# A change to a kernel

A Trainium2 kernel in Tile. Each change is traced through the code before it is run; then its result is given, and at the end why.

## The inputs

From the reference program:

~~~python
D_MODEL = 1024
BATCH = 1
SEQ = 512
DEPTH = 1
N_POOL_GROUPS = 4
POOL_GROUP_DIM = 128
POOL_WIDTH = N_POOL_GROUPS * POOL_GROUP_DIM
POOL_WINDOWS = (2, 4, 8, 16)
ATT_HEADS = 4
ATT_QK_DIM = 64
ATT_V_DIM = 2 * ATT_QK_DIM
ATT_QK_WIDTH = ATT_HEADS * 2 * ATT_QK_DIM
ATT_WIDTH = ATT_HEADS * ATT_V_DIM
Q_BLOCK = 128
REC_HEADS = 4
REC_K_DIM = 128
REC_V_DIM = 128
REC_K_WIDTH = REC_HEADS * REC_K_DIM
REC_WIDTH = REC_HEADS * REC_V_DIM
REC_CHUNK = 64
N_BRANCHES = 3
FFN_HIDDEN = ((math.ceil(8 * D_MODEL / 3) + 255) // 256) * 256
NORM_EPS = 1e-6
IN_SIZES = (
    POOL_WIDTH,
    ATT_QK_WIDTH, ATT_QK_WIDTH, ATT_WIDTH,
    REC_K_WIDTH, REC_K_WIDTH, REC_K_WIDTH,
    REC_WIDTH, REC_WIDTH,
    N_BRANCHES * D_MODEL,
)
IN_COLS = (POOL_WIDTH + 2 * ATT_QK_WIDTH + ATT_WIDTH + 3 * REC_K_WIDTH
           + 2 * REC_WIDTH + N_BRANCHES * D_MODEL)
kernel_name = "hybrid_pool_diffattn_hgrn2_encoder"
_drawn_inputs = setup_inputs
def setup_inputs(seed: int = 0) -> dict:
    key = jax.random.key(seed)
    ks = jax.random.split(key, 21)
    f32 = jnp.float32
    nrm = lambda k, shape: jax.random.normal(k, shape, f32)
    return {
        "x": nrm(ks[0], (BATCH, SEQ, D_MODEL)),
        "norm1_g": 1.0 + 0.02 * nrm(ks[1], (DEPTH, D_MODEL)),
        "w_in": nrm(ks[2], (DEPTH, D_MODEL, IN_COLS)) * D_MODEL ** -0.5,
        "pool_w": nrm(ks[3], (DEPTH, N_POOL_GROUPS, POOL_GROUP_DIM, POOL_GROUP_DIM)) * POOL_GROUP_DIM ** -0.5,
        "pool_scale": 1.0 + 0.1 * nrm(ks[4], (DEPTH, POOL_WIDTH)),
        "lam_q1": 0.1 * nrm(ks[5], (DEPTH, ATT_QK_DIM)),
        "lam_k1": 0.1 * nrm(ks[6], (DEPTH, ATT_QK_DIM)),
        "lam_q2": 0.1 * nrm(ks[7], (DEPTH, ATT_QK_DIM)),
        "lam_k2": 0.1 * nrm(ks[8], (DEPTH, ATT_QK_DIM)),
        "diff_norm_g": 1.0 + 0.02 * nrm(ks[9], (DEPTH, ATT_V_DIM)),
        "hgrn_lb": 0.5 * nrm(ks[10], (2, DEPTH, REC_K_WIDTH)),
        "hgrn_norm_g": 1.0 + 0.02 * nrm(ks[11], (DEPTH, REC_V_DIM)),
        "w_up_pool": nrm(ks[12], (DEPTH, POOL_WIDTH, D_MODEL)) * POOL_WIDTH ** -0.5,
        "w_up_attn": nrm(ks[13], (DEPTH, ATT_WIDTH, D_MODEL)) * ATT_WIDTH ** -0.5,
        "w_up_rec": nrm(ks[14], (DEPTH, REC_WIDTH, D_MODEL)) * REC_WIDTH ** -0.5,
        "w_out": nrm(ks[15], (DEPTH, D_MODEL, D_MODEL)) * D_MODEL ** -0.5,
        "norm2_g": 1.0 + 0.02 * nrm(ks[16], (DEPTH, D_MODEL)),
        "w_ffn_in": nrm(ks[17], (DEPTH, D_MODEL, 2 * FFN_HIDDEN)) * D_MODEL ** -0.5,
        "w_ffn_out": nrm(ks[18], (DEPTH, FFN_HIDDEN, D_MODEL)) * FFN_HIDDEN ** -0.5,
        "final_norm_g": 1.0 + 0.02 * nrm(ks[19], (D_MODEL,)),
    }
def setup_inputs(seed=0):
    import zlib
    import numpy as np
    out = dict(_drawn_inputs(seed))
    spreads = {}
    factors = {'lam_q1': 64.0,
     'lam_k2': 3.634,
     'diff_norm_g': 6.507,
     'hgrn_norm_g': 22.987,
     'norm2_g': 4.542,
     'final_norm_g': 8.061,
     'pool_scale': 3.42}
    for name, (base, spread) in spreads.items():
        noise = np.random.default_rng([zlib.crc32(name.encode()), seed]).standard_normal(out[name].shape)
        drawn = base * np.exp(spread * noise) if base else spread * noise
        out[name] = __import__('jax').numpy.asarray(drawn.astype(out[name].dtype))
    for name, factor in factors.items():
        out[name] = (out[name] * factor).astype(out[name].dtype)
    return out
~~~

## The kernel

This version passes the check below. Parts that the changes do not touch are left out, as marked.

~~~python
from contextlib import ExitStack, contextmanager
from itertools import islice
import numpy as np
import concourse.bass as bass
import concourse.tile as tile
from concourse import mybir
from concourse.masks import make_identity
from concourse._compat import with_exitstack
F32 = mybir.dt.float32
F32R = mybir.dt.float32r
U8 = mybir.dt.uint8
AF = mybir.ActivationFunctionType
ALU = mybir.AluOpType
PSUM = bass.MemoryType.PSUM
P = 128
S = 512
D = 1024
NB = S // P
KT = D // P
HEADS = 4
FFN = 2816
FT = FFN // P
EPS = 1e-6
WINDOWS = (2, 4, 8, 16)
LEVELS = (1, 2, 4, 8, 16, 32, 64)
OFF = {n: 512 * i for i, n in enumerate(("u", "aq", "ak", "av", "rq", "rf", "rb", "ri", "rg"))}
# ... lines 27 to 29 left out
class Pipe:
    def __init__(self):
        self.t = 0.0
        self.events = {}
    def mark(self, name):
        self.events[name] = self.t
    def run(self, streams):
        live = [[g, 0.0, None] for g in streams]
        while live:
# ... lines 39 to 42 left out
            free = [s for s in live if s[2] is None]
            assert free, [s[2] for s in live]
            s = next((s for s in free if s[1] <= self.t), None)
            if s is None:
# ... lines 47 to 50 left out
            except StopIteration:
                live = [o for o in live if o is not s]
                continue
            s[1] = self.t
            if y is not None and y[0] == "w":
                s[1] = self.t + y[1]
            elif y is not None:
                s[2] = y
@with_exitstack
def encoder_kernel(ctx: ExitStack, tc: tile.TileContext, x, norm1_g, w_in, pool_w, pool_scale,
                   lam_q1, lam_k1, lam_q2, lam_k2, diff_norm_g, hgrn_lb, hgrn_norm_g,
                   w_up_pool, w_up_attn, w_up_rec, w_out, norm2_g, w_ffn_in, w_ffn_out,
# ... lines 63 to 66 left out
    def pool(name, bufs=1, **kw):
        return tc.tile_pool(name=name, bufs=bufs, **kw)
    def mm(out_, lhsT, rhs, start, stop, chain=False):
        i = nc.tensor.matmul(out_, lhsT=lhsT, rhs=rhs, start=start, stop=stop, skip_group_check=chain)
        tc.keep_in_program_order(i)
        n = 1
        for d in rhs.shape[1:]:
            n *= d
        pipe.t += max(0.107, n * 0.0004167 + 0.002) if rhs.dtype == F32R else max(0.216, n * 0.001667 + 0.004)
# ... lines 76 to 78 left out
    def pad(where, nbytes, name):
        where.tile([P, nbytes // 4], F32, name=name, bufs=1)
    pad(ctx.enter_context(pool("top", side="right")), 192, "top")
    const = ctx.enter_context(pool("const"))
    wraw = ctx.enter_context(pool("wraw", 2))
    wsp = ctx.enter_context(pool("wsp", 3))
    small = ctx.enter_context(pool("small", 6))
    psum = ctx.enter_context(pool("psum", 3, space=PSUM))
    def bank(name, shape=(P, 512)):
        return psum.tile(list(shape), F32, name=name, bufs=2 if name == "tp" else 3)
    x2d = x[0]
# ... lines 90 to 96 stand in the diff
    nc.vector.memset(onesD, 1.0 / P)
    mhalf = const.tile([P, 8], F32, name="mhalf")
    nc.vector.memset(mhalf, -0.5)
    masks = const.tile([P, len(LEVELS), P], U8, name="masks")
    vecs = const.tile([14, P], F32, name="vecs")
    vcol = const.tile([P, 14], F32, name="vcol")
# ... lines 103 to 107 left out
    gain_r = vcol[:, 13:14]
    def pow_mhalf(dst, src):
        return nc.gpsimd.tensor_tensor(out=dst, in0=src, in1=mhalf[:, :src.shape[1]], op=ALU.pow).ins
    def rsqrt_eps(dst, mean):
        ms = small.tile([P, 8], F32, name="ms")[:, :mean.shape[1]]
        eng = nc.vector if mean.space == PSUM else nc.gpsimd
# ... lines 114 to 125 stand in the diff
            self.chunk, self.view, self.a, self.b, self.wpool = chunk, view, a, b, wpool
            chunk.left += 1
        def ready(self):
            return True
        def split(self):
            self.hi, self.lo = split_w(self.view(self.chunk.raw), self.a, self.b, self.wpool)
            self.chunk.left -= 1
    def split_w(view, a, b, wpool=None):
        hi = (wpool or wsp).tile([P, a, b], F32R, name="whi")
        lo = (wpool or wsp).tile([P, a, b], F32R, name="wlo")
        nc.scalar.copy(out=hi, in_=view)
        nc.vector.tensor_tensor(out=lo, in0=view, in1=hi.bitcast(F32), op=ALU.subtract)
        return hi, lo
    class Jobs:
        def __init__(self):
            self.jobs, self.chunks, self.parts = [], [], []
            self.i = self.c = self.p = 0
            self.held = 0
            self.loaded = None
        limit = 3
        def add(self, parts, body):
            self.jobs.append((parts, body))
            for p in parts:
                if p not in self.parts:
                    self.parts.append(p)
                if p.chunk not in self.chunks:
# ... lines 152 to 158 stand in the diff
                    self.c += 1
                    continue
                if self.p < len(self.parts):
                    p = self.parts[self.p]
                    if p.ready() and p.chunk.raw is not None and (p in need or p.wpool or self.held < self.limit):
                        p.split()
# ... lines 165 to 168 left out
        def stream(self, n):
            for parts, body in islice(self.jobs, self.i, self.i + n):
                self.i += 1
                self.pump(parts)
                yield from body(*parts)
                later = [p for ps, _ in self.jobs[self.i:self.i + 1] for p in ps]
                self.held -= sum(1 for p in parts if p not in later and not p.wpool)
                self.pump()
    jobs = Jobs()
    class PairChunk:
        def __init__(self, src1, src2):
            self.srcs, self.raw, self.left = (src1, src2), None, 0
            self.where = None
        def ready(self):
            return self.where is None or self.where in LAST
        def load(self):
            self.raw = (LAST[self.where] if self.where else wraw).tile([P, 2, KT, P], F32, name="raw")
            self.sums = None
            for c, src in enumerate(self.srcs):
                last = nc.sync.dma_start(out=self.raw[:, c], in_=src).ins
            return last
        def add(self):
            half = KT // 2 * P
            sums = self.sums = LAST["ws"].tile([P, 4, half], F32, name="sums", bufs=1)
            w11, w12 = strided(self.raw, 0, [[1, half]]), strided(self.raw, half, [[1, half]])
            nc.vector.tensor_tensor(out=strided(sums, 0, [[2 * half, 2], [1, half]]),
                                    in0=strided(self.raw, 0, [[3 * half, 2], [1, half]]),
                                    in1=strided(self.raw, 2 * half, [[0, 2], [1, half]]), op=ALU.add)
            nc.vector.tensor_tensor(out=sums[:, 3], in0=sums[:, 2], in1=w11, op=ALU.add)
            nc.vector.tensor_tensor(out=sums[:, 1], in0=sums[:, 3], in1=w12, op=ALU.add)
    @contextmanager
    def behind(after):
        with ExitStack() as st:
            for i in after:
                st.enter_context(tc.issue_after(i))
            yield
    class PairPart:
        wpool = None
        def __init__(self, chunk, which):
# ... lines 208 to 216 stand in the diff
            if self.which in (1, 2):
                if self.chunk.sums is None:
                    self.chunk.add()
                view = self.chunk.sums[:, 2:4] if self.which == 1 else self.chunk.sums[:, 0:2]
                hi = LAST["ws"].tile([P, 2, k * P], F32R, name="shi")
                nc.scalar.copy(out=hi, in_=view)
                lo = LAST["ws"].tile([P, 2, k * P], F32R, name="slo")
                nc.vector.tensor_tensor(out=lo, in0=view, in1=hi.bitcast(F32), op=ALU.subtract)
            elif self.which == 0:
                hi, lo = split_w(self.chunk.raw[:, 0], KT, P)
                hi, lo = (t.rearrange("p k c -> p (k c)").rearrange("p (n x) -> p n x", n=2) for t in (hi, lo))
            else:
                hi, lo = split_w(self.chunk.raw[:, 1, k:], k, P)
# ... lines 230 to 238 stand in the diff
        for i, (w, m) in enumerate(terms):
            for k in range(KT // 2):
                mm(ps, w[:, n, k, :], m[:, k, :], start and i == 0 and k == 0,
                   i == 2 and k == KT // 2 - 1, True)
                if k % 2:
                    yield
    class Forms:
        def __init__(self, hT):
            h, t = KT // 2, S // 2
            blocks = {n: tuple(x[:, a * h:a * h + h, b * t:b * t + t] for x in hT)
                      for n, a, b in (("r11", 0, 0), ("r12", 0, 1), ("r21", 1, 0), ("r22", 1, 1))}
            self.__dict__.update(blocks)
        def make(self, pool_, full, v):
            h, t = KT // 2, S // 2
            pad(pool_, 192, "forms_a")
            hi = pool_.tile([P, 4, h, t], F32R, name="fhi")
            lo = pool_.tile([P, 4, h, t], F32R, name="flo")
            f = {n: full[:, a * h:a * h + h, b * t:b * t + t]
                 for n, a, b in (("r11", 0, 0), ("r12", 0, 1), ("r21", 1, 0), ("r22", 1, 1))}
            v = [v[:, 2 * i:2 * i + 2].rearrange("p a (b t) -> p (a b) t", t=t) for i in range(4)]
            order = ("d", "n2", "n1", "n4")
            last = [None]
            def dve(form, **kw):
                with tc.issue_after(last[0]) if last[0] else ExitStack():
                    last[0] = form(**kw).ins
            def done(i):
                on_act = nc.scalar.copy(out=hi[:, i], in_=v[i]).ins
                setattr(self, order[i], (hi[:, i], lo[:, i]))
# ... lines 267 to 280 stand in the diff
        per = 1024 // nk
        for c in range(c0, c0 + ncols, step):
            n = min(step, c0 + ncols - c)
            ch = Chunk(v[:, :, c:c + n], nk, n)
            for j in range(0, n, per):
                yield Part(ch, lambda raw, j=j: raw[:, :, j:j + per], nk, per)
    def row_parts(w, kt0, nk, c0, wpool=None):
        v = w.rearrange("(kt p) c -> p kt c", p=P)
        for k in range(kt0, kt0 + nk, 4):
            n = min(4, kt0 + nk - k)
# ... lines 291 to 300 stand in the diff
        ws = slice(sub * P, sub * P + P)
        terms = [(part.hi, r[0]), (part.hi, r[1]), (part.lo, r[0])]
        if r_lo_last:
            terms[1:] = terms[:0:-1]
        for i, (w, m) in enumerate(terms):
            for k in range(nk):
                mm(ps[:, c], w[:, k, ws], m[:, k, c], i == 0 and k == 0, i == 2 and k == nk - 1)
                if k % 2:
                    yield
    def rows_mm(ps, a, bs, parts, per, ks=range(KT)):
        terms = [(a[0], "hi"), (a[1], "hi"), (a[0], "lo")]
        for i, (l, j) in enumerate(terms):
            for k in ks:
                mm(ps, l[:, k, bs], getattr(parts[k // per], j)[:, k % per, :],
                   i == 0 and k == 0, i == 2 and k == KT - 1)
                if k % 2:
                    yield
    def norm_rows(src, g_b, work, after=None):
        sq = work.tile([P, D], F32, name="hrow")
        ss = small.tile([P, 1], F32, name="ss")
        with tc.issue_after(after) if after is not None else ExitStack():
            nc.scalar.activation(out=sq, in_=src, func=AF.Square, scale=D ** -0.5, accum_out=ss)
        rstd = small.tile([P, 1], F32, name="rstd")
        on_pool = rsqrt_eps(rstd, ss)
        h = work.tile([P, D], F32, name="hrow")
        for half in range(2):
            cs = slice(half * 512, half * 512 + 512)
# ... lines 328 to 333 stand in the diff
        for j in range(4):
            c = half * 4 + j
            transpose(pt[:, j, :], h[:, c * P:(c + 1) * P], ident)
# ... lines 337 to 348 stand in the diff
    stY = ExitStack()
    yr = stY.enter_context(pool("yr", side="right"))
    hT = (hTp.tile([P, KT, S], F32R, name="hT_hi"), hTp.tile([P, KT, S], F32R, name="hT_lo"))
    w_in2 = w_in[0]
    w_cols = w_in2.rearrange("(kt p) c -> p kt c", p=P)
    st0 = ExitStack()
    xp = st0.enter_context(pool("xp", 4))
    xw = st0.enter_context(pool("xw", 3))
# ... lines 357 to 363 stand in the diff
        nc.sync.dma_start(out=t, in_=xblk[b])
        xt.append(t)
        if b >= 1:
            c = OFF[("rq", "rf", "rb")[b - 1]]
            t = xraw.tile([P, KT, P], F32, name="raw0")
            nc.sync.dma_start(out=t, in_=w_cols[:, :, c:c + P])
# ... lines 370 to 375 left out
    for i, l in enumerate((lam_q1, lam_k1, lam_q2, lam_k2)):
        nc.sync.dma_start(out=lam4[:, i, :], in_=l.broadcast_to([P, 64]))
    maskf = xg.tile([P, len(LEVELS), P], F32, name="maskf")
    nc.sync.dma_start(out=maskf, in_=c_masks)
    class First:
        wpool = None
    first = []
    def first_split(after):
        f = First()
        with tc.issue_after(after):
            f.hi, f.lo = split_w(first_raw[len(first)], KT, P)
        first.append(f)
    h01 = [norm_rows(xt[b], g_b, xw) for b in range(2)]
    on_act = []
    for b in range(2):
        where = ("tp", "rc")[b]
        rows_T(h01[b][0], hT, b, 0, h01[1][1], where)
        on_act.append(rows_T(h01[b][0], hT, b, 1, h01[1][1], where))
        if b == 0:
            first_split(on_act[0])
    h23 = [norm_rows(xt[b], g_b, xw, on_act[1])[0] for b in range(2, 4)]
    first_split(on_act[1])
    first_split(on_act[1])
    jobs.held = 3
    def small_vectors():
        vt = bank("tp")
        transpose(vt[:, 0:14], vecs, ident[0:14, 0:14])
        nc.vector.tensor_copy(out=vcol, in_=vt[:, 0:14])
        nc.vector.tensor_scalar(out=gain_a, in0=vcol[:, 12:13], scalar1=1.0 - (0.8 - 0.6), scalar2=None, op0=ALU.mult)
        raw_lb = vcol[:, 4:12]
        sm = xg.tile([P, 8], F32, name="sm")
        rs = xg.tile([P, 8], F32, name="rs")
        nc.vector.tensor_tensor(out=sm, in0=raw_lb, in1=raw_lb, op=ALU.subtract)
        nc.scalar.activation(out=sm, in_=sm, func=AF.Exp)
        nc.vector.reciprocal(out=rs, in_=sm)
        nc.vector.tensor_tensor(out=sm, in0=sm, in1=rs, op=ALU.mult)
        nc.vector.tensor_tensor(out=lb, in0=sm, in1=sm, op=ALU.subtract)
        nc.vector.tensor_scalar(out=om, in0=lb, scalar1=-1.0, scalar2=1.0, op0=ALU.mult, op1=ALU.add)
        lsum = xg.tile([P, 2], F32, name="lsum")
        ltmp = xg.tile([P, 64], F32, name="ltmp")
        for i in range(2):
            nc.vector.tensor_tensor_reduce(out=ltmp, in0=lam4[:, 2 * i, :], in1=lam4[:, 2 * i + 1, :], scale=1.0,
                                           scalar=0.0, op0=ALU.mult, op1=ALU.add, accum_out=lsum[:, i:i + 1])
        nc.scalar.activation(out=lsum, in_=lsum, func=AF.Exp)
        nc.vector.tensor_tensor(out=nlam, in0=lsum[:, 1:2], in1=lsum[:, 0:1], op=ALU.subtract)
        nc.vector.tensor_scalar(out=nlam, in0=nlam, scalar1=0.8 - 0.6, scalar2=None, op0=ALU.subtract)
# ... lines 422 to 433 stand in the diff
        sq = tmp.tile([P, S], F32, name="sqo", bufs=bufs)
        nc.scalar.activation(out=sq, in_=o_ps, func=AF.Square)
        nc.scalar.activation(out=og, in_=o_ps, func=AF.Copy, scale=gain)
        yield ("w", 1.3)
        sp = bank("tp")
        for b in range(NB):
            mm(sp[:, b:b + 1], sq[:, b * P:(b + 1) * P], onesD, True, True)
        r = small.tile([P, NB], F32, name="rso")
        if r0 is None:
            rsqrt_eps(r, sp[:, 0:NB])
        else:
            m = small.tile([P, NB], F32, name="mo")
            nc.vector.tensor_tensor(out=m, in0=sp[:, 0:NB], in1=r0, op=ALU.mult)
            nc.vector.tensor_tensor(out=m, in0=m, in1=r0, op=ALU.mult)
            nc.vector.tensor_scalar(out=m, in0=m, scalar1=EPS, scalar2=None, op0=ALU.add)
            pow_mhalf(r, m)
            nc.vector.tensor_tensor(out=r, in0=r, in1=r0, op=ALU.mult)
        yield ("w", 3.55)
        rb = bank("tp")
        for b in range(NB):
# ... lines 454 to 459 left out
    def gate_job(idx, dt):
        def body(part):
            ps = bank("mm")
            yield from cols_mm(ps, part, hT, KT)
# ... lines 464 to 467 left out
    def up_job(idx, dt, y, first, last_hl):
        def body(part):
            ps = bank("mm")
            yield from cols_mm(ps, part, y(), 4, dt % 2)
            sg = gate_sb.pop((idx, dt))
            if first:
                nc.vector.tensor_tensor(out=merged[:, dt, :], in0=ps, in1=sg, op=ALU.mult)
                return
            nc.vector.tensor_tensor(out=sg, in0=ps, in1=sg, op=ALU.mult)
            nc.vector.tensor_tensor(out=merged[:, dt, :], in0=merged[:, dt, :], in1=sg, op=ALU.add)
            if last_hl:
                hi, lo = last_hl()
                nc.scalar.copy(out=hi[:, dt, :], in_=merged[:, dt, :])
                nc.vector.tensor_tensor(out=lo[:, dt, :], in0=merged[:, dt, :],
                                        in1=hi[:, dt, :].bitcast(F32), op=ALU.subtract)
        return body
    class Branch:
        def __init__(self, idx, y, w_up, first=False, last_hl=None):
            self.idx, self.y, self.first, self.last_hl = idx, y, first, last_hl
            self.gates = col_parts(w_in2, KT, GATE0 + idx * D, D)
            self.ups = col_parts(w_up[0], 4, 0, D)
# ... lines 489 to 553 left out
        nc.scalar.copy(out=v_rec[:, b, cs], in_=ps)
# ... lines 555 to 564 left out
    def rec_scan(h):
# ... lines 566 to 571 left out
        pt = rh.tile([P, NB, S], F32, name="pt", bufs=3)
# ... lines 573 to 584 left out
        for b in range(NB):
            bs = slice(b * P, (b + 1) * P)
            mm(ps[:, b, :], kd[:, bs], q[:, bs], True, True)
        nc.scalar.copy(out=diag, in_=ps)
# ... lines 589 to 591 left out
        while n < 256:
            nb2 = S // (2 * n)
            ps = bank("rc", (P, NB, P))
            for b in range(NB):
                if n <= 64:
                    ks = kc[:, b * P:(b + 1) * P]
                    qs = strided(kq, b * P, [[2 * n, P // (2 * n)], [S + n, 2], [1, n]])
                else:
                    ks = kq[:, 2 + b % 2, b * P:(b + 1) * P]
# ... lines 601 to 643 left out
        nc.scalar.copy(out=y_rec[0][:, h, :], in_=og)
        nc.vector.tensor_tensor(out=y_rec[1][:, h, :], in0=og, in1=y_rec[0][:, h, :].bitcast(F32), op=ALU.subtract)
    cols = {n: col_parts(w_in2, KT, OFF[n] + P, 512 - P, P) for n in ("rq", "rf", "rb")}
# ... lines 647 to 658 left out
    for i, (cs, parts) in enumerate(vparts):
# ... lines 660 to 694 left out
        nc.scalar.copy(out=vh[:, b, cs], in_=ps)
        nc.vector.tensor_tensor(out=vl[:, b, cs], in0=ps, in1=vh[:, b, cs].bitcast(F32), op=ALU.subtract)
    def att_head(h):
# ... lines 698 to 701 left out
        at, (vh, vl), aT, y_attn = ATT["at"], ATT["v"], ATT["aT"], ATT["y"]
# ... lines 703 to 707 left out
        def scores(i):
            bs = slice(i * P, (i + 1) * P)
# ... lines 710 to 727 left out
        def turn(i):
            bs = slice(i * P, (i + 1) * P)
            p = probs.pop(i)
            pt = bank("tp", (P, NB, P))
# ... lines 732 to 759 left out
        nc.scalar.copy(out=y_attn[0][:, h, :], in_=og)
# ... lines 761 to 769 left out
    for i, (cs, parts) in enumerate(aparts):
# ... lines 771 to 805 left out
    def pool_mix():
        for g in range(4):
# ... lines 808 to 812 left out
            nc.vector.scalar_tensor_tensor(out=y[1][:, g, :], in0=ps, scalar=pscale[:, g:g + 1],
                                           in1=y[0][:, g, :].bitcast(F32), op0=ALU.mult, op1=ALU.subtract)
        mark("M")
    cols["u"] = col_parts(w_in2, KT, OFF["u"], 512)
    for g, win in enumerate(WINDOWS):
        jobs.add([next(cols["u"])], pool_job(g, win))
# ... lines 819 to 824 left out
    br_att = Branch(1, lambda: ATT["y"], w_up_attn, last_hl=lambda: LAST["m"])
# ... lines 826 to 831 left out
    def out_quarter_job(cs, first):
        def body(*parts):
            m, x2 = LAST["m"], LAST["x2"]
            pss = {}
            for b in range(3 if first else 0):
                pss[b] = bank("mm")[:, 0:256]
                yield from rows_mm(pss[b], m, slice(b * P, (b + 1) * P), parts, 4, range(KT - 2))
            for b in range(NB):
                ps = pss.get(b)
                if ps is None:
                    ps = bank("mm")[:, 0:256]
                yield from rows_mm(ps, m, slice(b * P, (b + 1) * P), parts, 4, range(KT - 2 if b in pss else 0, KT))
                nc.vector.tensor_tensor(out=x2[:, b, cs], in0=x2[:, b, cs], in1=ps, op=ALU.add)
        return body
    def out_last_job():
        def body(*parts):
            for b in range(NB):
                ps = bank("mm")
                yield from rows_mm(ps, LAST["m"], slice(b * P, (b + 1) * P), parts, 2)
                x2 = LAST["x2"]
                nc.vector.tensor_tensor(out=x2[:, b, 512:], in0=x2[:, b, 512:], in1=ps, op=ALU.add)
                OUT[b] = norm_rows(x2[:, b, :], OUT["g"], OUT["w"])[0]
                mark(f"N{b}")
        return body
    def norm2_stream():
        for b in range(NB):
            yield ("e", f"N{b}", 4.2)
            h = OUT.pop(b)
            rows_T(h, OUT["hT"], b, 0, full=OUT["full"])
# ... lines 861 to 867 stand in the diff
            return LAST["wp"].tile(*a, **k)
    out_parts = list(row_parts(w_out[0], 0, KT, 512, Late()))
    jobs.add(out_parts, out_last_job())
    FF = {}
    wf = w_ffn_in[0]
    def ffn_pair_evac(j, pg, pu):
        sl = FF["t"].tile([P, S], F32, name="silu")
        nc.scalar.activation(out=sl, in_=pg, func=AF.Silu)
        nc.vector.tensor_tensor(out=hid_of(j), in0=pu, in1=sl, op=ALU.mult)
    def hid_of(j):
        return FF["hid"][j // 8][:, j % 8, :]
    hid_parts = {}
    def hid_split(half, jp):
        if (half, jp) in hid_parts:
            return
        early = half == 0 and jp < 2
        hi, lo = ((LAST["ws"] if early else FF["hs"]).tile([P, 2, S], F32R, name=n)
                  for n in (("shi", "slo") if early else ("hhi", "hlo")))
        j = 2 * jp
        view = FF["hid"][j // 8][:, j % 8:j % 8 + 2, :]
        nc.scalar.copy(out=hi, in_=view)
        nc.vector.tensor_tensor(out=lo, in0=view, in1=hi.bitcast(F32), op=ALU.subtract)
        hid_parts[half, jp] = hi, lo
    def ffn_start_job(p1, u0, g0):
        yield ("e", "H1", 1.3)
        yield from pair_bodies[1][0](p1)
        FF["first"] = [bank("mm"), bank("rc")]
        yield from cols_mm(FF["first"][0], g0, OUT["hT"], KT, 0, 0, 256)
        yield ("e", "H3", 1.3)
        yield from cols_mm(FF["first"][0], g0, OUT["hT"], KT, 0, 256, 256, True)
        yield from cols_mm(FF["first"][1], u0, OUT["hT"], KT)
    class TilePart:
        wpool = None
        def __init__(self, chunk, c):
            self.chunk, self.c = chunk, c
            chunk.left += 1
        def ready(self):
            return True
        def split(self):
            self.hi, self.lo = split_w(self.chunk.raw[:, self.c], KT, P)
            self.chunk.left -= 1
    def ffn_cols(j):
        return [wf[:, o + j * P:o + (j + 1) * P].rearrange("(kt p) c -> p kt c", p=P) for o in (FFN, 0)]
    def ffn_pair_bodies(j):
        c = {}
        def first(part):
            f = FF["forms"]
            c["x"], c["zy"] = bank("mm")[:, 0:256], bank("rc")
            c["u"] = FF["t"].tile([P, S], F32, name="u")
            yield from product(c["x"], part, 0, f.r11, True)
            nc.scalar.copy(out=c["u"][:, 0:256], in_=c["x"])
            yield from product(c["zy"][:, 0:256], part, 1, f.r21, True)
        def second(part):
# ... lines 921 to 941 stand in the diff
            nc.scalar.activation(out=c["sl"][:, 0:256], in_=c["x"], func=AF.Silu, scale=-1.0)
            nc.vector.tensor_tensor(out=hid_of(j), in0=c["sl"], in1=c["u"], op=ALU.mult)
            if j == FT - 1:
                for jp in range(2):
# ... lines 946 to 952 stand in the diff
    jobs.add([pairs[1][0], u0, g0], ffn_start_job)
    n_out = len(jobs.jobs)
    for j in range(1, FT):
        for i in range(0 if j > 1 else 1, 4):
            jobs.add([pairs[j][i]], pair_bodies[j][i])
    n_ffn = len(jobs.jobs)
# ... lines 959 to 971 stand in the diff
            w = 512 if half == 0 else 256
            cs = slice(half * 512 + q * w, half * 512 + (q + 1) * w)
            nc.vector.tensor_tensor(out=x2[:, b, cs], in0=x2[:, b, cs], in1=acc[:, q * w:(q + 1) * w], op=ALU.add)
            junk = FF["t"].tile([P, S], F32, name="silu")
            nc.scalar.activation(out=junk[:, 0:w], in_=x2[:, b, cs], func=AF.Square, scale=D ** -0.5,
# ... lines 977 to 989 stand in the diff
        nc.sync.dma_start(out=outb[b][:, 512:], in_=x2[:, b, 512:])
    def ffn_out_job(half, jp):
        def body(part):
            if jp == 0:
                names = ("rc", "rc", "rc", "tp") if half == 0 else ("mm", "mm", "mm", "tp")
                FF.setdefault("acc", {})[half] = [bank(n) for n in names]
            for ahead in range(half * NPC + jp, min(half * NPC + jp + 3, 2 * NPC)):
                hid_split(*divmod(ahead, NPC))
            for b in range(NB):
                ffn_out_step(half, b, jp, part, FF["acc"][half][b])
                if half == 0 and jp == NPC - 1:
                    ffn_out_evac(0, b)
                yield
# ... lines 1003 to 1010 stand in the diff
        ps = list(row_parts(w_ffn_out[0], 0, FT, half * 512))
        n = NPC if half == 0 else NPC - TAIL
        for jp in range(n):
            jobs.add([ps[jp]], ffn_out_job(half, jp))
        if half:
            jobs.add(ps[n:], ffn_tail_job)
    pipe.run([rec_scan(h) for h in range(HEADS)] + [jobs.stream(n_rec)])
    stR.close()
    mp = stA.enter_context(pool("mp"))
    merged = mp.tile([P, KT, S], F32, name="merged")
    ya = stA.enter_context(pool("ya"))
    with ExitStack() as st:
# ... lines 1023 to 1027 left out
        ATT["v"] = (ap1.tile([P, NB, 512], F32R, name="va_hi"), ap1.tile([P, NB, 512], F32R, name="va_lo"))
        ATT["aT"] = (ap1.tile([P, NB, S], F32R, name="aT_hi"), ap1.tile([P, NB, S], F32R, name="aT_lo"))
        pipe.run([att_head(h) for h in range(HEADS)] + [jobs.stream(n_att - n_rec)])
    stY.close()
    stX = ExitStack()
    LAST["x2"] = stX.enter_context(pool("x2p", side="right")).tile([P, NB, D], F32, name="x2")
    nc.sync.dma_start(out=LAST["x2"], in_=x2d.rearrange("(b p) d -> p b d", p=P))
    with ExitStack() as st:
# ... lines 1036 to 1040 left out
        POOL["rc"] = pp.tile([P, 4, S], F32, name="rcnt")
        nc.sync.dma_start(out=POOL["rc"], in_=c_rcnt.rearrange("o g t -> o (g t)").broadcast_to([P, 4 * S])
                            .rearrange("p (g t) -> p g t", g=4))
        pipe.run([pool_mix(), jobs.stream(n_pool - n_att)])
    stM = ExitStack()
    pad(stM.enter_context(pool("m_a", side="right")), 192, "m_a")
# ... lines 1047 to 1052 stand in the diff
    pad(h2p, 192, "h2_a")
    OUT["hT"] = (h2p.tile([P, KT, S], F32R, name="h2_hi"), h2p.tile([P, KT, S], F32R, name="h2_lo"))
    pad(h2p, 64, "h2_b")
    fp = ctx.enter_context(pool("fp"))
    FF["stats"] = fp.tile([P, 64], F32, name="stats")
    hp = ctx.enter_context(pool("hp"))
    full = OUT["full"] = hp.tile([P, KT, S], F32, name="hid")
    FF["t"] = ctx.enter_context(pool("ft", 2))
    with ExitStack() as st:
        OUT["w"] = st.enter_context(pool("nw", 2))
        OUT["g"] = st.enter_context(pool("ng")).tile([P, D], F32, name="g2b")
        nc.sync.dma_start(out=OUT["g"], in_=norm2_g.broadcast_to([P, D]))
        LAST["pl"] = st.enter_context(pool("pl"))
        FF["forms"] = Forms(OUT["hT"])
        pipe.run([norm2_stream(), jobs.stream(n_out - n_last)])
    stM.close()
    hp2 = ctx.enter_context(pool("hp2", 2))
    LAST["ws"] = ctx.enter_context(pool("wss", 2))
    with ExitStack() as st:
# ... lines 1072 to 1079 stand in the diff
    nc.sync.dma_start(out=FF["g"], in_=final_norm_g.rearrange("(o d) -> o d", o=1).broadcast_to([P, D]))
    FF["hs"] = ctx.enter_context(pool("hs", 3))
    pipe.run([jobs.stream(len(jobs.jobs) - n_ffn)])
    stX.close()
_INS = ["x", "norm1_g", "w_in", "pool_w", "pool_scale", "lam_q1", "lam_k1", "lam_q2", "lam_k2",
        "diff_norm_g", "hgrn_lb", "hgrn_norm_g", "w_up_pool", "w_up_attn", "w_up_rec", "w_out",
        "norm2_g", "w_ffn_in", "w_ffn_out", "final_norm_g"]
_OUTS = [((1, S, D), "float32")]
def _shape_constants():
    i = np.arange(P)
    s, t = i[:, None], i[None, :]
    masks = np.stack([((s // (2 * n)) == (t // (2 * n))) & ((s // n) != (t // n)) for n in LEVELS], axis=1)
# ... lines 1092 to 1096 left out
    for w in WINDOWS:
        lo = np.clip(t - w // 2, 0, S - 1)
        hi = np.clip(t + w // 2 - 1, 0, S - 1)
        rc.append(1.0 / (hi - lo + 1))
    return {"c_masks": masks.astype(np.float32), "c_dist": dist.astype(np.float32),
            "c_rcnt": np.stack(rc)[None].astype(np.float32)}
def kernel(**inputs):
# ... lines 1104 to 1106 left out
    from concourse import mybir as _mybir
    from concourse.bass_utils import run_bass_kernel_spmd as _run
# ... lines 1109 to 1115 left out
    for i, (shape, dtype) in enumerate(_OUTS):
# ... lines 1117 to 1123 left out
~~~

## The check

Each version is built for the chip and then run in the instruction-level simulator with its race detector on. The run must end, and the outputs must be finite and agree with the reference within bounds. A version can fail by a data race, a semaphore race, a deadlock, NaN or inf, wrong values, a read of memory that it has not written, or a refusal by the build. The simulator fills memory that was never written with NaN and refuses most reads of bytes that still belong to an earlier tile. Tile gives a tile its slot at its first write; tiles of one tag take their slots in the order in which the code first writes them, while other ready work may be reordered; a deadlock over slots is found when the kernel is built.

## Change 1, to the kernel above

~~~diff
--- before.py
+++ after.py
@@ -90,7 +90,7 @@
     xblk = x2d.rearrange("(b p) d -> b p d", p=P)
     warm = const.tile([P, 1], F32, name="warm")
     nc.vector.memset(warm, 0.0)
-    nc.scalar.activation(out=warm, in_=warm, func=AF.Exp)
+    warmed = nc.scalar.activation(out=warm, in_=warm, func=AF.Exp).ins
     ident = const.tile([P, P], F32, name="ident")
     make_identity(nc, ident)
     onesD = const.tile([P, 1], F32, name="onesD")
@@ -114,12 +114,12 @@
         eng.tensor_scalar(out=ms, in0=mean, scalar1=1.0, scalar2=EPS, op0=ALU.mult, op1=ALU.add)
         return pow_mhalf(dst, ms)
     class Chunk:
-        def __init__(self, src, a, b):
-            self.src, self.a, self.b, self.raw, self.left = src, a, b, None, 0
+        def __init__(self, src, a, b, where=None):
+            self.src, self.a, self.b, self.raw, self.left, self.where = src, a, b, None, 0, where
         def ready(self):
-            return True
+            return self.where is None or self.where in LAST
         def load(self):
-            self.raw = wraw.tile([P, self.a, self.b], F32, name="raw")
+            self.raw = (LAST[self.where] if self.where else wraw).tile([P, self.a, self.b], F32, name="raw")
             return nc.sync.dma_start(out=self.raw, in_=self.src).ins
     class Part:
         def __init__(self, chunk, view, a, b, wpool=None):
@@ -152,7 +152,7 @@
                     self.chunks.append(p.chunk)
         def pump(self, need=()):
             while True:
-                live = [c for c in self.chunks[:self.c] if c.left]
+                live = [c for c in self.chunks[:self.c] if c.left and not c.where]
                 if self.c < len(self.chunks) and len(live) < 2 and self.chunks[self.c].ready():
                     with tc.issue_after(self.loaded) if self.loaded else ExitStack():
                         self.loaded = self.chunks[self.c].load()
@@ -208,9 +208,10 @@
             self.chunk, self.which = chunk, which
             chunk.left += 1
         def ready(self):
-            return self.which in (0, 3) or "ws" in LAST
+            after = self.chunk.after[self.which]
+            return (after is None or after in FF) and (self.which in (0, 3) or "ws" in LAST)
         def split(self):
-            with behind(FF["forms"].last) if self.chunk.behind else ExitStack():
+            with behind(FF.get(self.chunk.after[self.which], ())):
                 self.sums_and_split()
         def sums_and_split(self):
             k = KT // 2
@@ -230,9 +231,9 @@
                 hi, lo = (t.rearrange("p k c -> p (k c)").rearrange("p (n x) -> p n x", n=1) for t in (hi, lo))
             self.hi, self.lo = (t.rearrange("p n (k c) -> p n k c", c=P) for t in (hi, lo))
             self.chunk.left -= 1
-    def pair_parts(src1, src2, behind=False):
+    def pair_parts(src1, src2, after=(None,) * 4):
         ch = PairChunk(src1, src2)
-        ch.behind = behind
+        ch.after = after
         return [PairPart(ch, i) for i in range(4)]
     def product(ps, part, n, r, start):
         terms = [(part.hi, r[0]), (part.hi, r[1]), (part.lo, r[0])]
@@ -267,14 +268,14 @@
                 dve(tt, out=lo[:, i], in0=v[i], in1=hi[:, i].bitcast(F32), op=ALU.subtract)
                 return on_act, last[0]
             tt, stt = nc.vector.tensor_tensor, nc.vector.scalar_tensor_tensor
-            dve(tt, out=v[2], in0=f["r11"], in1=f["r12"], op=ALU.subtract)
             dve(tt, out=v[0], in0=f["r22"], in1=f["r12"], op=ALU.subtract)
             dve(stt, out=v[1], in0=v[0], scalar=-1.0, in1=f["r11"], op0=ALU.mult, op1=ALU.subtract)
-            done(2)
+            dve(tt, out=v[2], in0=f["r11"], in1=f["r12"], op=ALU.subtract)
+            done(1)
+            FF["forms_mid"] = done(2)
             dve(stt, out=v[3], in0=v[1], scalar=-1.0, in1=f["r21"], op0=ALU.mult, op1=ALU.subtract)
-            self.last = done(1)
             done(0)
-            self.end = done(3)
+            FF["forms_end"] = done(3)
     def col_parts(w, nk, c0, ncols, step=None):
         v = w.rearrange("(kt p) c -> p kt c", p=P)
         step = step or 2048 // nk
@@ -291,10 +292,10 @@
             ch = Chunk(v[:, k:k + n, c0:c0 + 512], n, 512)
             for j in range(0, n, 2):
                 yield Part(ch, lambda raw, j=j: raw[:, j:j + 2, :], 2, 512, wpool)
-    def quarter_parts(w, c0, n):
+    def quarter_parts(w, c0, n, where=None):
         v = w.rearrange("(kt p) c -> p kt c", p=P)
         for c in range(0, n, 256):
-            ch = Chunk(v[:, :, c0 + c:c0 + c + 256], KT, 256)
+            ch = Chunk(v[:, :, c0 + c:c0 + c + 256], KT, 256, where if c == 0 else None)
             yield slice(c, c + 256), [Part(ch, lambda raw, j=j: raw[:, j:j + 4, :], 4, 256) for j in (0, 4)]
     def cols_mm(ps, part, r, nk, sub=0, lo_col=0, n=512, r_lo_last=False):
         c = slice(lo_col, lo_col + n)
@@ -328,6 +329,7 @@
             on_dve = nc.vector.scalar_tensor_tensor(out=h[:, cs], in0=src[:, cs], scalar=rstd, in1=g_b[:, cs],
                                                     op0=ALU.mult, op1=ALU.mult).ins
         return h, on_dve
+    LAST = {}
     def rows_T(h, hT, b, half, after=None, where="tp", full=None):
         hi, lo = hT
         pt = bank(where, (P, 4, P))
@@ -337,12 +339,13 @@
         ks = slice(half * 4, half * 4 + 4)
         bs = slice(b * P, (b + 1) * P)
         on_act = nc.scalar.copy(out=hi[:, ks, bs], in_=pt).ins
-        with tc.issue_after(after) if after is not None else ExitStack():
-            nc.vector.tensor_tensor(out=lo[:, ks, bs], in0=pt, in1=hi[:, ks, bs].bitcast(F32), op=ALU.subtract)
         if full is not None:
             nc.scalar.copy(out=full[:, ks, bs], in_=pt)
+        with tc.issue_after(after) if after is not None else ExitStack():
+            LAST["hT_lo"] = nc.vector.tensor_tensor(out=lo[:, ks, bs], in0=pt, in1=hi[:, ks, bs].bitcast(F32),
+                                                    op=ALU.subtract).ins
+        LAST["hT_hi"] = on_act
         return on_act
-    LAST = {}
     stA = ExitStack()
     gp = stA.enter_context(pool("gp", 4))
     hTp = stA.enter_context(pool("hTp"))
@@ -357,7 +360,8 @@
     xg = st0.enter_context(pool("xg"))
     xraw = st0.enter_context(pool("xraw", 3))
     g_b = xg.tile([P, D], F32, name="g1b")
-    nc.scalar.dma_start(out=g_b, in_=norm1_g.broadcast_to([P, D]))
+    with tc.issue_after(warmed):
+        nc.scalar.dma_start(out=g_b, in_=norm1_g.broadcast_to([P, D]))
     xt, first_raw = [], []
     for b in range(NB):
         t = xp.tile([P, D], F32, name="xin")
@@ -422,12 +426,13 @@
     ps0 = [bank("mm") for _ in range(3)]
     for i in range(3):
         for n, _ in enumerate(cols_mm(ps0[i], first[i], hT, KT, 0, 0, 256)):
-            if (i, n) in ((0, 11), (2, 3)):
-                b = 2 if i == 0 else 3
+            if (i, n) in ((1, 5), (2, 5)):
+                b = 1 + i
                 rows_T(h23[b - 2], hT, b, 0)
                 rows_T(h23[b - 2], hT, b, 1)
-    small_vectors()
-    nc.vector.tensor_copy(out=masks, in_=maskf)
+    with tc.issue_after(LAST["hT_lo"]):
+        small_vectors()
+        nc.vector.tensor_copy(out=masks, in_=maskf)
     st0.close()
     def head_norm(o_ps, tmp, gain, r0=None, bufs=2):
         og = tmp.tile([P, S], F32, name="og", bufs=bufs)
@@ -861,7 +866,7 @@
             yield ("w", 0.3)
             rows_T(h, OUT["hT"], b, 1, full=OUT["full"])
             mark(f"H{b}")
-    for cs, parts in quarter_parts(w_out[0], 0, 512):
+    for cs, parts in quarter_parts(w_out[0], 0, 512, "wx"):
         jobs.add(parts, out_quarter_job(cs, cs.start == 0))
     class Late:
         def tile(self, *a, **k):
@@ -921,21 +926,26 @@
             f = FF["forms"]
             y = c["y"] = c["zy"][:, 256:]
             c["g"] = FF["t"].tile([P, S // 2], F32, name="g2")
-            for n in ("y", "x") if j == 1 else ("x", "y"):
-                if n == "x":
-                    yield from product(c["x"], part, 1, f.n2, False)
-                    nc.scalar.copy(out=c["u"][:, 256:], in_=c["x"])
-                else:
-                    yield from product(y, part, 0, f.n1, True)
-                    nc.scalar.copy(out=c["g"], in_=y)
+            yield from product(c["x"], part, 1, f.n2, False)
+            nc.scalar.copy(out=c["u"][:, 256:], in_=c["x"])
+            yield from product(y, part, 0, f.n1, True)
+            nc.scalar.copy(out=c["g"], in_=y)
         def third(part):
             f = FF["forms"]
+            if j == 1:
+                with behind(FF["forms_end"]):
+                    pairs[2][1].chunk.add()
             c["sl"] = FF["t"].tile([P, S], F32, name="silu")
             yield from product(c["x"], part, 0, f.d, False)
-            nc.vector.tensor_tensor(out=c["g"], in0=c["x"], in1=c["g"], op=ALU.add)
+            on_dve = nc.vector.tensor_tensor(out=c["g"], in0=c["x"], in1=c["g"], op=ALU.add).ins
+            if j == 1:
+                FF["g1"] = (on_dve,)
             nc.scalar.activation(out=c["sl"][:, 256:], in_=c["g"], func=AF.Silu, scale=-1.0)
             yield from product(c["y"], part, 1, f.r22, False)
             nc.vector.tensor_tensor(out=c["u"], in0=c["u"], in1=c["zy"], op=ALU.add)
+            if j == 1:
+                with behind(FF["forms_end"][:1] + FF["g1"]):
+                    ffn_pair_evac(0, *FF["first"])
         def fourth(part):
             f = FF["forms"]
             yield from product(c["x"], part, 0, f.n4, False)
@@ -946,7 +956,8 @@
                     hid_split(0, jp)
         return first, second, third, fourth
     pair_bodies = {j: ffn_pair_bodies(j) for j in range(1, FT)}
-    pairs = {j: pair_parts(*ffn_cols(j), j in (2, 3)) for j in range(1, FT)}
+    after = {1: (None, None, "forms_mid", "forms_mid"), 2: ("g1",) * 4, 3: ("g1",) * 4}
+    pairs = {j: pair_parts(*ffn_cols(j), after.get(j, (None,) * 4)) for j in range(1, FT)}
     plain = PairChunk(*ffn_cols(0))
     plain.where = "pl"
     u0, g0 = TilePart(plain, 0), TilePart(plain, 1)
@@ -959,13 +970,14 @@
     outb = out[0].rearrange("(b p) d -> b p d", p=P)
     NPC = FT // 2
     TAIL = 2
-    def ffn_out_step(half, b, jp, part, acc):
+    def ffn_out_step(half, b, jp, part, acc, cols=slice(0, 512)):
         t = hid_parts[half, jp]
         bs = slice(b * P, (b + 1) * P)
         for kk in range(2):
             k = 2 * jp + kk
             for i, (a, j) in enumerate([(0, "hi"), (1, "hi"), (0, "lo")]):
-                mm(acc, t[a][:, kk, bs], getattr(part, j)[:, kk, :], k == 0 and i == 0, k == FT - 1 and i == 2)
+                mm(acc[:, cols], t[a][:, kk, bs], getattr(part, j)[:, kk, cols], k == 0 and i == 0,
+                   k == FT - 1 and i == 2, True)
     def ffn_out_evac(half, b):
         x2, stats, acc = LAST["x2"], FF["stats"], FF["acc"][half][b]
         for q in range(1 if half == 0 else 2):
@@ -977,13 +989,14 @@
                                  accum_out=stats[:, 3 * b + half + q:3 * b + half + q + 1])
             nc.vector.tensor_tensor(out=x2[:, b, cs], in0=x2[:, b, cs], in1=FF["g"][:, cs], op=ALU.mult)
         if half == 0:
+            nc.vector.tensor_scalar(out=stats[:, 3 * b:3 * b + 1], in0=stats[:, 3 * b:3 * b + 1], scalar1=1.0,
+                                    scalar2=EPS, op0=ALU.mult, op1=ALU.add)
             return
-        ss = small.tile([P, 2], F32, name="ss2")
-        nc.gpsimd.tensor_tensor(out=ss[:, 0:1], in0=stats[:, 3 * b:3 * b + 1], in1=stats[:, 3 * b + 1:3 * b + 2],
-                                op=ALU.add)
-        nc.gpsimd.tensor_tensor(out=ss[:, 1:2], in0=ss[:, 0:1], in1=stats[:, 3 * b + 2:3 * b + 3], op=ALU.add)
+        ms = small.tile([P, 1], F32, name="ss2")
+        nc.vector.scalar_tensor_tensor(out=ms, in0=stats[:, 3 * b + 1:3 * b + 2], scalar=stats[:, 3 * b:3 * b + 1],
+                                       in1=stats[:, 3 * b + 2:3 * b + 3], op0=ALU.add, op1=ALU.add)
         rstd = small.tile([P, 1], F32, name="rstd")
-        rsqrt_eps(rstd, ss[:, 1:2])
+        pow_mhalf(rstd, ms)
         nc.scalar.activation(out=x2[:, b, 0:512], in_=x2[:, b, 0:512], func=AF.Copy, scale=rstd)
         nc.scalar.dma_start(out=outb[b][:, 0:512], in_=x2[:, b, 0:512])
         nc.vector.tensor_scalar(out=x2[:, b, 512:], in0=x2[:, b, 512:], scalar1=rstd, scalar2=None, op0=ALU.mult)
@@ -1003,8 +1016,9 @@
         return body
     def ffn_tail_job(*parts):
         for b in range(NB):
-            for i, p in enumerate(parts):
-                ffn_out_step(1, b, NPC - TAIL + i, p, FF["acc"][1][b])
+            for cs in ((slice(0, 512),) if b < NB - 1 else (slice(0, 256), slice(256, 512))):
+                for i, p in enumerate(parts):
+                    ffn_out_step(1, b, NPC - TAIL + i, p, FF["acc"][1][b], cs)
             ffn_out_evac(1, b)
             yield
     for half in range(2):
@@ -1047,6 +1061,7 @@
     mhp = stM.enter_context(pool("mhp", side="right"))
     LAST["m"] = (mhp.tile([P, KT, S], F32R, name="m_hi"), mhp.tile([P, KT, S], F32R, name="m_lo"))
     LAST["wp"] = stM.enter_context(pool("wop", 4, side="right"))
+    LAST["wx"] = stA.enter_context(pool("wx"))
     pipe.run([jobs.stream(n_last - n_pool)])
     stA.close()
     h2p = ctx.enter_context(pool("h2p"))
@@ -1072,8 +1087,6 @@
         sums = hp2.tile([P, KT, S], F32, name="hid2")
         FF["forms"].make(st.enter_context(pool("forms")), full, sums)
         FF["hid"] = [p.tile([P, 8, S], F32, name=n) for p, n in ((hp2, "hid2"), (hp, "hid"), (hp2, "hid2"))]
-        with behind(FF["forms"].end):
-            ffn_pair_evac(0, *FF["first"])
         jobs.limit = 4
         pipe.run([jobs.stream(n_ffn - n_out)])
     FF["g"] = ctx.enter_context(pool("gf")).tile([P, D], F32, name="gfb")
~~~

### Trace

1. The diff in order.
- The warm Exp's handle is kept as `warmed`. The norm1 gain DMA on the scalar queue is placed behind it.
- `Chunk` gains `where`, and `pump` drops chunks with a `where` from `live`. The first w_out quarter loads into a new pool `wx` in `stA`, 8 × 256 × 4 = 8192 bytes.
- `PairPart.ready` and `split` use `chunk.after`, which holds keys into `FF`. `Forms.make` is reordered and writes `FF["forms_mid"]` and `FF["forms_end"]`.
- `LAST = {}` moves up. `rows_T` does the `full` copy before `lo` and stores handles. Blocks 2 and 3 are transposed at (1,5) and (2,5). `small_vectors` goes behind `hT_lo`.
- `second` uses one order for all j. `third` at j=1 adds the sums of pair 2, sets `g1`, and evacuates pair 0, which was done before the run.
- The final norm adds EPS in `stats` on VectorE. The tail splits block 3 into two column halves.

2. Warm-up. `with tc.issue_after(warmed)` only orders one ACT-queue DMA behind an earlier ACT instruction. The edge points backward in code, to an Exp that waits only for its memset, so it cannot form a cycle.

3. `live`. Does every chunk have `where`? `Chunk` sets it by default, `PairChunk` sets `self.where = None`, and `plain.where = "pl"` is set explicitly. wraw has 2 slots, and `len(live) < 2` still counts every chunk that uses wraw. With plain excluded, pairs[1] and pairs[2] may be resident together, which is exactly two slots. Plain has its own pool `pl`.

4. Can the wx chunk be read after `stA.close()`? The quarter jobs fall after `n_last`, or the line defining it is among those left out; the bad case is assumed. `LAST["wx"]` is set before `pipe.run([jobs.stream(n_last - n_pool)])`, so the load occurs in that run. A w_up matrix gives 2 chunks and 4 parts, each part serving two dt. Before dt=7, held counts 1 for its part. The limit of 3 then admits both parts of quarter 0: `p in need or p.wpool or self.held < self.limit`. After dt=7 held is 2 and one part of quarter 1 follows. Once the ups are split `live` is empty, so the quarter 0 load is not blocked. Both reads of raw are therefore emitted before the close, and the pool's release waits for them.

5. Space at wx, in bytes: wraw 16384, wsp 24576, gp 8192, hT 32768, merged 16384, ya taken as 16384, wx 8192, x2 16384, m 32768, wop 4 × 2 × 4096 = 32768. The sum is 204800. The Trainium skill's SBUF page gives about 208 KiB usable, which leaves about 8,000. The visible const tiles are ident 512, masks 896, vecs 512 and several of 32 to 64. Small has 6 buffers of perhaps eight to ten 32-byte tags, under 2 KiB. With pads this is near 5 KiB. Some const lines and the size of `ya` are left out, so the total is not exact, but nothing printed exceeds the limit. The pool stack order is sound: the inner left pools are closed, and wx is the last one of `stA`.

6. First section. `cols_mm` yields 3 × 4 = 12 times, n = 0..11, so (1,5) and (2,5) each occur once with b = 2 and 3. `ps0` uses columns 0 to 255, which blocks 0 and 1 wrote. Could `small_vectors` behind `LAST["hT_lo"]` block the tp slots that hT_lo needs? Its `vt` comes after both rows_T calls in code, and matmuls keep program order. The key is set by earlier rows_T calls. In `rows_T`, all readers of `pt` are still emitted, and `full` is independent of `lo`.

7. Forms. v[0]=r22−r12, v[1]=−v[0]−r11, v[2]=r11−r12, v[3]=−v[1]−r21: each input is written before it is read, and the values are the former ones. done(1), done(2), done(0), done(3) fill all four. `.last` and `.end` are gone; the printed users of them are replaced. `second` now reads n2 then n1, both made before the run. The start on `y` clears the bits of the zy bank, but its first half gets no further matmul, so nothing is lost.

8. Readiness. Can the head part stay unready? pairs[1][0] has None, and `FF.get(None, ())` is empty. pairs[1][2] and [3] need `forms_mid`, set by `make` before the run. pairs[2] needs `g1`, set inside third(1), while the first job that needs pairs[2][0] follows fourth(1). No wait is left unanswerable. wsp: pairs[1][3] holds one slot while pairs[2][0] takes another.

9. `pairs[2][1].chunk.add()` in third(1). Is raw loaded? Pairs[2] is next after plain, and live counts at most pairs[1], so the load has been emitted. `sums` has bufs=1: the readers of pair 1's sums are the splits of [1][1] and [1][2]. The latter is split by `self.pump(parts)` before third's body starts, so the slot can be released. The later split skips the add because `sums` is not None; `load`, which resets it, ran before.

10. Delayed evacuation of pair 0. PSUM slots: mm holds x of j=1 and first[0], rc holds zy and first[1]; the third slot of each tag is free for j=2, and evac is emitted before j=2. `silu` has 2 buffers: c["sl"] is first written by the half Silu, then evac's `sl`. The next `silu` tile belongs to j=2, after evac has been read. The edges go to forms_end's ACT copy and to g1, both earlier. hid[0] is first written here and read at the end; sums and hid[0] occupy the two hid2 slots, and hid[2] waits for the forms' reads.

11. Final norm. Half 0 writes stats[3b], then adds EPS once. Half 1 writes 3b+1 and 3b+2. `ms` is (3b+1 + 3b) + (3b+2), the mean plus EPS. `pow_mhalf` on GPSIMD reads SBUF only, with mhalf[:, :1]. All operands are [P,1] at partition 0, so VectorE's quadrant rule is met. The value agrees with the earlier code up to rounding.

12. Tail. Block 3 has k = 18..21, so start is false in both column halves. The bits set at k=0 over 512 columns remain, and the Trainium skill's PSUM page says a matmul without `first_mm` adds where the bit is set. Each half receives every term once. Evac follows both halves and reads the same bank, which Tile orders. `chain=True` only skips the group check.

13. Weighing. No fault was found on a printed line. The riskiest new access is the wx raw tile across `stA.close()`, closed by `self.held < self.limit` admitting both quarter 0 parts; the next is the single `sums` slot, closed by `self.pump(parts)` before third. The remaining doubt is the space total with left-out const lines. The forecast is a pass.

Verdict before the run: it passes the check (chance of passing: 84 in 100).

### Result

The version passed the check. It also gave the right result on a Trainium2 chip.

## Why change 1 passed

A near version deadlocked:

~~~text
DeadlockException: Deadlock detected!
Tile raw_4903 (needed by I-4904, InstDMACopy from kernel.py::188) is waiting for a slot of tag 'raw' (without tag= or offset=, a tile's tag is its name) of pool 'wraw' (bufs=2); all of that tag's slots are held by raw_4406, raw_4420.
Tile sums_4887 (needed by I-4888, InstTensorTensor from kernel.py::194) is waiting for a slot of tag 'sums' (without tag= or offset=, a tile's tag is its name) of pool 'wss' (bufs=1); all of that tag's slots are held by sums_4883.
If the tiles on a line above must be live at the same time, raise bufs= for their tag or give some of them another tag.
[cut]
~~~

From that version to this one:

~~~diff
--- before.py
+++ after.py
@@ -927,13 +927,13 @@
             y = c["y"] = c["zy"][:, 256:]
             c["g"] = FF["t"].tile([P, S // 2], F32, name="g2")
-            for n in ("x", "y"):
-                if n == "x":
-                    yield from product(c["x"], part, 1, f.n2, False)
-                    nc.scalar.copy(out=c["u"][:, 256:], in_=c["x"])
-                else:
-                    yield from product(y, part, 0, f.n1, True)
-                    nc.scalar.copy(out=c["g"], in_=y)
+            yield from product(c["x"], part, 1, f.n2, False)
+            nc.scalar.copy(out=c["u"][:, 256:], in_=c["x"])
+            yield from product(y, part, 0, f.n1, True)
+            nc.scalar.copy(out=c["g"], in_=y)
         def third(part):
             f = FF["forms"]
+            if j == 1:
+                with behind(FF["forms_end"]):
+                    pairs[2][1].chunk.add()
             c["sl"] = FF["t"].tile([P, S], F32, name="silu")
             yield from product(c["x"], part, 0, f.d, False)
@@ -1088,6 +1088,4 @@
         FF["forms"].make(st.enter_context(pool("forms")), full, sums)
         FF["hid"] = [p.tile([P, 8, S], F32, name=n) for p, n in ((hp2, "hid2"), (hp, "hid"), (hp2, "hid2"))]
-        with behind(FF["forms_end"]):
-            pairs[2][1].chunk.add()
         jobs.limit = 4
         pipe.run([jobs.stream(n_ffn - n_out)])
~~~

The tag `sums` has one slot: `sums = self.sums = LAST["ws"].tile([P, 4, half], F32, name="sums", bufs=1)`. Pair 2's sums may therefore be written only once every reader of pair 1's sums is done. Those readers are the splits of `pairs[1][1]` and `pairs[1][2]`.

In this version `pairs[2][1].chunk.add()` stands at the head of `third` for j=1. `self.pump(parts)` runs before `yield from body(*parts)`, so both splits are already in the code order and the slot can come free. Pair 2's own splits cannot come early, since `"g1"` enters `FF` later in the same body.

The near version called the add before `pipe.run([jobs.stream(n_ffn - n_out)])`. Until then `LAST["ws"]` had only just been set and nothing of pair 1 had been summed. The ids fit this: `sums_4883` is likely pair 2's tile, followed by its three adds, and `sums_4887`, needed by I-4888, likely pair 1's. Pair 1 waits for a slot whose remaining readers are pair 2's splits, whose jobs follow pair 1's. The full `wraw` (`raw_4406`, `raw_4420`, with `raw_4903` waiting) follows from that, likely pairs 1 and 2 unreleased and pair 3 loading.

The rule is the one stated under the check: tiles of one tag are first written in the order in which the code writes them. The loop over `("x", "y")` was only unrolled.

The trace in hindsight. Step 9 decided it: `bufs=1`, the two reading splits, and "split by `self.pump(parts)` before third's body starts". The near version had the same slot and the same splits, but its add stood before them. Step 13 ranked this second, behind the `wx` tile. The near run shows the sums order to be the tighter risk.

The result settles the space doubt of step 5, which rested on left-out const lines and a taken size for `ya`. It does not show where the left-out line defines `n_last`; step 4 assumed the worse case, and the pass is consistent with it. The recounts hold: 204800 bytes against about 208 KiB, 12 yields, k = 18 to 21, and wraw's two slots.

To carry over. When a precompute of a later stage's tile is hoisted and its tag has one slot, check that no reader of the earlier tile of that tag that is emitted after the new first write depends on it, and that no earlier stage on which the hoisted tile's readers depend still has to write its own tile after it.
